# Issue order of the high and low weight products inside each eight-tile block of the streamed matmul loop

A Trainium2 kernel in Tile, reviewed for correctness before it was run.

## The reference

~~~python
import math
import jax
import jax.numpy as jnp
from jax import lax
import numpy as np
D_MODEL = 2048
BATCH = 1
SEQ = 256
DEPTH = 1
GRID_W = 64
HEAD_DIM = 128
NA_HEADS = 4
NA_WIN_R = 8
NA_WIN_C = 16
DA_HEADS = 4
DA_QK_DIM = 64
DA_V_DIM = 2 * DA_QK_DIM
DA_BLOCK = 128
GDN_HEADS = 8
GDN_DK = 128
GDN_DV = 128
GDN_CONV = 5
GDN_CHUNK = 64
N_BRANCHES = 3
FFN_HIDDEN = (((8 * D_MODEL + 2) // 3 + 255) // 256) * 256
RMS_EPS = 1e-6
NA_W = NA_HEADS * HEAD_DIM
DA_QK_W = DA_HEADS * 2 * DA_QK_DIM
DA_V_W = DA_HEADS * DA_V_DIM
GDN_K_W = GDN_HEADS * GDN_DK
GDN_V_W = GDN_HEADS * GDN_DV
GDN_CONV_CH = 2 * GDN_K_W + GDN_V_W
IN_SIZES = (NA_W, NA_W, NA_W, DA_QK_W, DA_QK_W, DA_V_W, GDN_K_W, GDN_K_W, GDN_V_W, GDN_V_W, 2 * GDN_HEADS, 2 * GDN_HEADS)
IN_WIDTH = sum(IN_SIZES)
kernel_name = "hybrid_natten_diffattn_gdn_block"
def _rms(x, g):
    xf = x.astype(jnp.float32)
    y = xf * lax.rsqrt(jnp.mean(xf * xf, axis=-1, keepdims=True) + RMS_EPS)
    return (y * g.astype(jnp.float32)).astype(x.dtype)
def _l2norm(x):
    xf = x.astype(jnp.float32)
    return xf * lax.rsqrt(jnp.sum(xf * xf, axis=-1, keepdims=True) + RMS_EPS)
def _split_cols(u):
    parts, start = [], 0
    for size in IN_SIZES:
        parts.append(u[..., start:start + size])
        start += size
    return parts
def _neighbourhood_attention(q, k, v, rpb):
    b, s, h, d = q.shape
    rows = s // GRID_W
    kr = min(NA_WIN_R, rows)
    kc = NA_WIN_C
    qg = q.reshape(b, rows, GRID_W, h, d)
    kg = k.reshape(b, rows, GRID_W, h, d)
    vg = v.reshape(b, rows, GRID_W, h, d)
    col = jnp.arange(GRID_W)
    col_start = jnp.clip(col - kc // 2, 0, GRID_W - kc)
    col_idx = col_start[:, None] + jnp.arange(kc)[None, :]
    col_bias_idx = col_idx - col[:, None] + (NA_WIN_C - 1)
    scale = d ** -0.5
    def row_block(args):
        q_row, r = args
        r_start = jnp.clip(r - kr // 2, 0, rows - kr)
        k_band = lax.dynamic_slice_in_dim(kg, r_start, kr, axis=1)
        v_band = lax.dynamic_slice_in_dim(vg, r_start, kr, axis=1)
        k_nb = k_band[:, :, col_idx]
        v_nb = v_band[:, :, col_idx]
        row_bias_idx = r_start + jnp.arange(kr) - r + (NA_WIN_R - 1)
        bias = rpb[:, row_bias_idx][:, :, col_bias_idx]
        sc = jnp.einsum('bwhd,brwchd->bhwrc', q_row, k_nb).astype(jnp.float32) * scale
        sc = sc + bias.transpose(0, 2, 1, 3)[None].astype(jnp.float32)
        p = jax.nn.softmax(sc.reshape(b, h, GRID_W, kr * kc), axis=-1).reshape(b, h, GRID_W, kr, kc)
        return jnp.einsum('bhwrc,brwchd->bwhd', p.astype(v.dtype), v_nb)
    out = lax.map(row_block, (jnp.moveaxis(qg, 1, 0), jnp.arange(rows)))
    return jnp.moveaxis(out, 0, 1).reshape(b, s, h, d)
def _diff_attention(q, k, v, lam, lam_init, subln_g):
    b, s, h, _, dq = q.shape
    nblk = s // DA_BLOCK
    scale = dq ** -0.5
    slopes = jnp.asarray([2.0 ** (-8.0 * (i + 1) / h) for i in range(h)], dtype=jnp.float32)
    kpos = jnp.arange(s)
    qb = jnp.moveaxis(q.reshape(b, nblk, DA_BLOCK, h, 2, dq), 1, 0)
    def block(args):
        q_blk, i = args
        qpos = i * DA_BLOCK + jnp.arange(DA_BLOCK)
        dist = jnp.abs(qpos[:, None] - kpos[None, :]).astype(jnp.float32)
        alibi = -slopes[:, None, None] * dist[None]
        sc = jnp.einsum('bqhcd,bkhcd->bhcqk', q_blk, k).astype(jnp.float32) * scale + alibi[None, :, None]
        p = jax.nn.softmax(sc, axis=-1)
        a = p[:, :, 0] - lam * p[:, :, 1]
        return jnp.einsum('bhqk,bkhd->bqhd', a.astype(v.dtype), v)
    o = lax.map(block, (qb, jnp.arange(nblk)))
    o = jnp.moveaxis(o, 0, 1).reshape(b, s, h, v.shape[-1])
    return _rms(o, subln_g) * (1.0 - lam_init)
def _short_conv(x, w):
    ch = x.shape[-1]
    return lax.conv_general_dilated(
        x, w[:, None, :].astype(x.dtype), window_strides=(1,),
        padding=[(GDN_CONV // 2, GDN_CONV // 2)],
        dimension_numbers=('NWC', 'WIO', 'NWC'), feature_group_count=ch)
def _chunk_gated_delta(q, k, v, beta, g):
    b, h, s, dk = q.shape
    dv = v.shape[-1]
    C = GDN_CHUNK
    n = s // C
    q = q.reshape(b, h, n, C, dk)
    k = k.reshape(b, h, n, C, dk)
    v = v.reshape(b, h, n, C, dv)
    beta = beta.reshape(b, h, n, C)
    gc = jnp.cumsum(g.reshape(b, h, n, C), axis=-1)
    tri_incl = jnp.tril(jnp.ones((C, C), dtype=bool))
    tri_strict = jnp.tril(jnp.ones((C, C), dtype=bool), -1)
    decay = jnp.exp(jnp.where(tri_incl, gc[..., :, None] - gc[..., None, :], -jnp.inf))
    kb = k * beta[..., None]
    a = jnp.where(tri_strict, jnp.einsum('bhnid,bhnjd->bhnij', kb, k) * decay, 0.0)
    eye = jnp.eye(C, dtype=jnp.float32)
    t = lax.linalg.triangular_solve(eye + a, jnp.broadcast_to(eye, a.shape),
                                    left_side=True, lower=True, unit_diagonal=True)
    u = jnp.einsum('bhnij,bhnjd->bhnid', t, v * beta[..., None])
    w = jnp.einsum('bhnij,bhnjd->bhnid', t, kb * jnp.exp(gc)[..., None])
    qg = q * jnp.exp(gc)[..., None]
    a_intra = jnp.einsum('bhnid,bhnjd->bhnij', q, k) * decay
    k_tail = k * jnp.exp(gc[..., -1:] - gc)[..., None]
    g_last = jnp.exp(gc[..., -1])
    def step(state, inp):
        u_i, w_i, qg_i, ai_i, kt_i, gl_i = inp
        v_new = u_i - jnp.einsum('bhcd,bhde->bhce', w_i, state)
        o = jnp.einsum('bhcd,bhde->bhce', qg_i, state) + jnp.einsum('bhij,bhje->bhie', ai_i, v_new)
        state = state * gl_i[..., None, None] + jnp.einsum('bhcd,bhce->bhde', kt_i, v_new)
        return state, o
    xs = tuple(jnp.moveaxis(z, 2, 0) for z in (u, w, qg, a_intra, k_tail, g_last))
    _, o = lax.scan(step, jnp.zeros((b, h, dk, dv), jnp.float32), xs)
    return jnp.moveaxis(o, 0, 2).reshape(b, h, s, dv)
def _gated_deltanet(q, k, v, z, beta_logit, alpha_logit, conv_w, a_log, dt_bias, norm_g):
    b, s, _ = q.shape
    hh = GDN_HEADS
    qkv = jax.nn.silu(_short_conv(jnp.concatenate([q, k, v], axis=-1), conv_w))
    q, k, v = qkv[..., :GDN_K_W], qkv[..., GDN_K_W:2 * GDN_K_W], qkv[..., 2 * GDN_K_W:]
    q = (_l2norm(q.reshape(b, s, hh, GDN_DK)) * GDN_DK ** -0.5).transpose(0, 2, 1, 3)
    k = _l2norm(k.reshape(b, s, hh, GDN_DK)).transpose(0, 2, 1, 3)
    v = v.reshape(b, s, hh, GDN_DV).astype(jnp.float32).transpose(0, 2, 1, 3)
    beta = jax.nn.sigmoid(beta_logit.astype(jnp.float32).reshape(b, s, 2, hh))
    g = -jnp.exp(a_log.astype(jnp.float32)) * jax.nn.softplus(
        alpha_logit.astype(jnp.float32).reshape(b, s, 2, hh) + dt_bias.astype(jnp.float32))
    beta = beta.transpose(2, 0, 3, 1)
    g = g.transpose(2, 0, 3, 1)
    o_f = _chunk_gated_delta(q, k, v, beta[0], g[0])
    o_b = jnp.flip(_chunk_gated_delta(jnp.flip(q, 2), jnp.flip(k, 2), jnp.flip(v, 2),
                                      jnp.flip(beta[1], -1), jnp.flip(g[1], -1)), 2)
    o = (o_f + o_b).transpose(0, 2, 1, 3).astype(z.dtype)
    o = _rms(o, norm_g) * jax.nn.silu(z.reshape(b, s, hh, GDN_DV))
    return o.reshape(b, s, GDN_V_W)
def setup_inputs(seed: int = 0) -> dict:
    key = jax.random.key(seed)
    ks = jax.random.split(key, 32)
    f32 = jnp.float32
    L, D = DEPTH, D_MODEL
    def nrm(k, shape, scale):
        return jax.random.normal(k, shape, f32) * scale
    dt = jnp.exp(jax.random.uniform(ks[18], (L, 2, GDN_HEADS), f32, math.log(1e-3), math.log(1e-1)))
    return {
        "x": nrm(ks[0], (BATCH, SEQ, D), 1.0),
        "c": nrm(ks[1], (BATCH, D), 1.0),
        "ada_w": nrm(ks[2], (L, D, 6 * D), 0.5 * D ** -0.5),
        "ada_b": nrm(ks[3], (L, 6 * D), 0.02),
        "norm1_g": 1.0 + nrm(ks[4], (L, D), 0.02),
        "norm2_g": 1.0 + nrm(ks[5], (L, D), 0.02),
        "w_in": nrm(ks[6], (L, D, IN_WIDTH), D ** -0.5),
        "gate_w": nrm(ks[7], (L, D, N_BRANCHES * D), D ** -0.5),
        "gate_b": nrm(ks[8], (L, N_BRANCHES * D), 0.1),
        "na_qnorm_g": 1.0 + nrm(ks[9], (L, HEAD_DIM), 0.02),
        "na_knorm_g": 1.0 + nrm(ks[10], (L, HEAD_DIM), 0.02),
        "na_rpb": nrm(ks[11], (L, NA_HEADS, 2 * NA_WIN_R - 1, 2 * NA_WIN_C - 1), 0.1),
        "da_qnorm_g": 1.0 + nrm(ks[12], (L, DA_QK_DIM), 0.02),
        "da_knorm_g": 1.0 + nrm(ks[13], (L, DA_QK_DIM), 0.02),
        "da_lambda": nrm(ks[14], (L, 4, DA_QK_DIM), 0.1),
        "da_subln_g": 1.0 + nrm(ks[15], (L, DA_V_DIM), 0.02),
        "gdn_conv_w": nrm(ks[16], (L, GDN_CONV, GDN_CONV_CH), GDN_CONV ** -0.5),
        "gdn_a_log": jnp.log(jax.random.uniform(ks[17], (L, 2, GDN_HEADS), f32, 1.0, 16.0)),
        "gdn_dt_bias": dt + jnp.log(-jnp.expm1(-dt)),
        "gdn_norm_g": 1.0 + nrm(ks[19], (L, GDN_DV), 0.02),
        "w_branch_a": nrm(ks[20], (L, NA_W, D), NA_W ** -0.5),
        "w_branch_b": nrm(ks[21], (L, DA_V_W, D), DA_V_W ** -0.5),
        "w_branch_c": nrm(ks[22], (L, GDN_V_W, D), GDN_V_W ** -0.5),
        "w_out": nrm(ks[23], (L, D, D), D ** -0.5),
        "ffn_w1": nrm(ks[24], (L, D, FFN_HIDDEN), D ** -0.5),
        "ffn_w3": nrm(ks[25], (L, D, FFN_HIDDEN), D ** -0.5),
        "ffn_w2": nrm(ks[26], (L, FFN_HIDDEN, D), FFN_HIDDEN ** -0.5),
    }
def reference(x, c, ada_w, ada_b, norm1_g, norm2_g, w_in, gate_w, gate_b,
              na_qnorm_g, na_knorm_g, na_rpb, da_qnorm_g, da_knorm_g, da_lambda, da_subln_g,
              gdn_conv_w, gdn_a_log, gdn_dt_bias, gdn_norm_g,
              w_branch_a, w_branch_b, w_branch_c, w_out, ffn_w1, ffn_w3, ffn_w2):
    b, s, d = x.shape
    for l in range(DEPTH):
        mod = jax.nn.silu(c) @ ada_w[l] + ada_b[l]
        sh1, sc1, gt1, sh2, sc2, gt2 = jnp.split(mod[:, None, :], 6, axis=-1)
        h = _rms(x, norm1_g[l]) * (1.0 + sc1) + sh1
        (na_q, na_k, na_v, da_q, da_k, da_v,
         gd_q, gd_k, gd_v, gd_z, gd_beta, gd_alpha) = _split_cols(h @ w_in[l])
        ya = _neighbourhood_attention(
            _rms(na_q.reshape(b, s, NA_HEADS, HEAD_DIM), na_qnorm_g[l]),
            _rms(na_k.reshape(b, s, NA_HEADS, HEAD_DIM), na_knorm_g[l]),
            na_v.reshape(b, s, NA_HEADS, HEAD_DIM), na_rpb[l]).reshape(b, s, NA_W)
        lam_init = 0.8 - 0.6 * math.exp(-0.3 * l)
        lp = da_lambda[l].astype(jnp.float32)
        lam = jnp.exp(jnp.sum(lp[0] * lp[1])) - jnp.exp(jnp.sum(lp[2] * lp[3])) + lam_init
        yb = _diff_attention(
            _rms(da_q.reshape(b, s, DA_HEADS, 2, DA_QK_DIM), da_qnorm_g[l]),
            _rms(da_k.reshape(b, s, DA_HEADS, 2, DA_QK_DIM), da_knorm_g[l]),
            da_v.reshape(b, s, DA_HEADS, DA_V_DIM), lam, lam_init, da_subln_g[l]).reshape(b, s, DA_V_W)
        yc = _gated_deltanet(gd_q, gd_k, gd_v, gd_z, gd_beta, gd_alpha,
                             gdn_conv_w[l], gdn_a_log[l], gdn_dt_bias[l], gdn_norm_g[l])
        gates = jax.nn.sigmoid(h @ gate_w[l] + gate_b[l]).reshape(b, s, N_BRANCHES, d)
        merged = (gates[:, :, 0] * (ya @ w_branch_a[l])
                  + gates[:, :, 1] * (yb @ w_branch_b[l])
                  + gates[:, :, 2] * (yc @ w_branch_c[l]))
        x = x + gt1 * (merged @ w_out[l])
        h2 = _rms(x, norm2_g[l]) * (1.0 + sc2) + sh2
        x = x + gt2 * ((jax.nn.silu(h2 @ ffn_w1[l]) * (h2 @ ffn_w3[l])) @ ffn_w2[l])
    return x
_drawn_inputs = setup_inputs
def setup_inputs(seed=0):
    import zlib
    import numpy as np
    out = dict(_drawn_inputs(seed))
    spreads = {}
    factors = {'norm1_g': 8.0,
     'norm2_g': 8.0,
     'gate_b': 8.0,
     'na_qnorm_g': 8.0,
     'na_knorm_g': 8.0,
     'na_rpb': 8.0,
     'da_qnorm_g': 8.0,
     'da_knorm_g': 8.0,
     'da_lambda': 5.346,
     'da_subln_g': 8.0,
     'gdn_norm_g': 8.0}
    for name, (base, spread) in spreads.items():
        noise = np.random.default_rng([zlib.crc32(name.encode()), seed]).standard_normal(out[name].shape)
        drawn = base * np.exp(spread * noise) if base else spread * noise
        out[name] = jnp.asarray(drawn.astype(out[name].dtype))
    for name, factor in factors.items():
        out[name] = (out[name] * factor).astype(out[name].dtype)
    return out
~~~

## The kernel before

This version passed the check below.

Parts that the change does not touch are left out, as marked.

~~~python
import numpy as np
import concourse.bass as bass
from concourse import mybir
F32 = mybir.dt.float32
F32R = mybir.dt.float32r
AF = mybir.ActivationFunctionType
ALU = mybir.AluOpType
AX = mybir.AxisListType
PSUM = bass.MemoryType.PSUM
P = 128
T = 256
D = 2048
KT = 16
EPS = 1e-6
LAM_INIT = 0.2
K1, K2, NW, WIDE = 4, 8, 16, 8
ADA_1, ADA_OVER = 21, 6
WARM, WARM_2 = 3, 14
NPAGE, NHALF = 31, 4
SHORT = 8
ADA_AT, ADA_MID = 9, (64, 84)
W = dict(col=4, tok=3, kn=6, s=2, sm=12, sm2=22, pt=5, av=3, gs=21, gt=5, dec=3, prep=3, a=8, x0=9,
         l1=8, l2=6, l3=10, kv=18, uu=6, sw=5, so=6, go=2, conv=2, z=9, sqn=8, pgn=1, sqd=8, pgd=2,
         sqo=8, pgo=1, sqg=8, pgg=7, sqf=18, pgf=8, fin=4, wa=2, wb=2, wt=3, wd=3, wk=2)
SET_LNEXP = "natural_log_exp_and_others"
SET_SILU = "silu_and_others"
SET_SIGM = "sigmoid_and_others"
WIN_ORDER = ["n%d" % i for i in range(12)]
for _i in range(12):
    WIN_ORDER += ["c%d" % (2 * _i), "d%d" % _i, "c%d" % (2 * _i + 1)]
WIN_ORDER += ["z%d" % i for i in range(8)] + ["ba"]
V_ADAB, V_G1, V_G2, V_GB, V_CW = 0, 96, 112, 128, 176
V_NAQ, V_NAK, V_DAQ, V_DAK, V_SUB, V_GN, V_ALOG, V_DTB = range(296, 304)
V_N = 304
C_ID, C_TRIF, C_TRIB, C_XOR, C_RAMP, C_BLK = 0, 128, 256, 384, 384 + 7 * 128, 768 + 7 * 128
C_N = C_BLK + P
def stream_plan():
    groups, order = [], []
    def add(new, wide=0):
        base = len(groups)
        groups.extend(new)
        for i in range(len(new[0][1]) if wide else 0):
            order.extend((base + g, i) for g in range(wide))
        for g in range(wide, len(new)):
            order.extend((base + g, i) for i in range(len(new[g][1])))
    def add_in(part, ns, k0, k1, wide=0):
        add([(("in", part, n), [("win", k, n) for k in range(k0, k1)]) for n in ns], wide)
    n_in = len(WIN_ORDER)
    add_in(0, range(NW), 0, K1, NW)
    add_in(0, range(NW, 2 * NW), 0, K2, NW)
    add_in(1, range(NW), K1, K2)
    add_in(0, range(2 * NW, n_in), 0, K2)
    add_in(2, range(n_in), K2, KT, WIDE)
    add([(("ga", n), [("gate", k, n) for k in range(16)]) for n in range(16)])
    add([(("pa", n), [("wa", k, n) for k in range(4)]) for n in range(16)])
    for n in range(16):
        add([(("gb", n), [("gate", k, 16 + n) for k in range(16)]),
             (("pb", n), [("wb", k, n) for k in range(4)])])
    add([(("gc", n), [("gate", k, 32 + n) for k in range(16)]) for n in range(16)])
    add([(("pc", n), [("wc", k, n) for k in range(8)]) for n in range(16)])
    add([(("out", n), [("wout", k, n) for k in range(16)]) for n in range(16)], 4)
    add([((w, n), [("w" + w[1], k, n) for k in range(16)]) for n in range(44) for w in ("f1", "f3")], 4)
    add([(("f2", n), [("w2", k, n) for k in range(44)]) for n in range(16)])
    return groups, order
def ada_plan():
    return [[k, 16 + k] for k in range(16)] + [[16 * sec + k for k in range(16)] for sec in (2, 3, 4, 5)]
def hybrid_kernel(tc, xT, wst, ada, vec, crow, cst, nab, lamv, out):
    nc = tc.nc
    from contextlib import ExitStack
    es = ExitStack()
    pool = lambda name, bufs, **k: es.enter_context(tc.tile_pool(name=name, bufs=bufs, **k))
    one = pool("one", 1)
    rawp = pool("raw", 6)
    whl = pool("whl", 3)
    mtp = pool("mt", 3)
    pgp = pool("pg", NPAGE)
    ps = pool("ps", 4, space=PSUM)
    side_es = ExitStack()
    sdp = side_es.enter_context(tc.tile_pool(name="sdp", bufs=1))
    sdp2 = side_es.enter_context(tc.tile_pool(name="cv", bufs=2))
    hpp = side_es.enter_context(tc.tile_pool(name="hp", bufs=NHALF))
    uid = [0]
    def nm(s):
        uid[0] += 1
        return "%s_%d" % (s, uid[0])
    def page(name, dt=F32, p=None):
        return (p or pgp).tile([P, 1024], dt, tag="pg", name=nm(name))
    def half(name, dt=F32):
        return hpp.tile([P, 512], dt, tag="hp", name=nm(name))
    def quarter(name):
        return mtp.tile([P, T], F32, tag="mt", name=nm(name))
    def quarter2(name):
        return late[0].tile([P, T], F32, tag="q2", name=nm(name))
    def psd():
        return ps.tile([P, 512], F32, tag="sd", name=nm("sd"))
    def pmm():
        return ps.tile([P, 512], F32, tag="mm", name=nm("mm"))
    def small(name, w, p=None):
        return (p or one).tile([P, w], F32, name=nm(name))
    V = nc.vector
    prev = {}
    def chain(name, i):
        if prev.get(name) is not None:
            tc.add_manual_dep(i.ins, prev[name].ins.name, nosync, reason="order")
        prev[name] = i
        return i
    pin = {"dve": True, "act": True}
    def ordered(name, f):
        def g(*a, **k):
            i = f(*a, **k)
            if pin[name]:
                chain(name, i)
            return i
        return g
    act, copy = ordered("act", nc.scalar.activation), ordered("act", nc.scalar.copy)
    def mm(*a, **k):
        return chain("pe", nc.tensor.matmul(*a, **k))
    def transpose(*a):
        return chain("pe", nc.tensor.transpose(*a))
    tt, stt, ts = (ordered("dve", f) for f in (V.tensor_tensor, V.scalar_tensor_tensor, V.tensor_scalar))
    nosync = mybir.DependencyInfo(mybir.DependencyClass.NoSync, mybir.DependencyReason.DATA)
    phase = {"gate": None, "ins": []}
    def special(i):
        if phase["gate"] is not None:
            tc.add_manual_dep(i.ins, phase["gate"].ins.name, nosync, reason="table phase")
        phase["ins"].append(i)
        return i
    def new_phase(name):
        g = nc.scalar.preload_act_table_set(name)
        for i in phase["ins"]:
            tc.add_manual_dep(g.ins, i.ins.name, nosync, reason="table phase")
        if phase["gate"] is not None:
            tc.add_manual_dep(g.ins, phase["gate"].ins.name, nosync, reason="table phase")
        phase["gate"], phase["ins"] = g, []
    def sact(*a, **k):
        return special(act(*a, **k))
    sb = small("sb", D)
    crs = [page("cr")[0:1, :] for _ in range(2)]
    for u in range(2):
        nc.sync.dma_start(crs[u], crow[:, u * 1024:(u + 1) * 1024])
    new_phase(SET_SILU)
    vt = small("vec", V_N)
    nc.scalar.dma_start(vt, vec)
    om = small("om", 2 * P)
    ONE, MEAN = om[:, :P], om[:, P:]
    V.memset(MEAN, 1.0 / P)
    V.memset(ONE, 1.0)
    ct = small("cst", C_N, sdp)
    IDN = ct[:, C_ID:C_ID + P]
    MEAN1 = MEAN[:, 0:1]
    BLK, TRIF, TRIB = ct[:, C_BLK:C_BLK + P], ct[:, C_TRIF:C_TRIF + P], ct[:, C_TRIB:C_TRIB + P]
    eps = small("eps", 1)
    V.memset(eps, EPS)
    def col(i):
        return vt[:, i:i + 1]
    xpg = []
    def load_x():
        t = page("x")
        nc.sync.dma_start(t, xT[len(xpg)])
        xpg.append(t)
    load_x()
    load_x()
    def tile_of(pages, k):
        return pages[k // 4][:, (k % 4) * T:(k % 4 + 1) * T]
    for u in range(2):
        sact(crs[u], crs[u], AF.Silu)
    sqs = []
    def squares():
        sqs.append(page("sq"))
        act(sqs[-1], xpg[len(sqs) - 1], AF.Square)
    for u in range(4):
        pt = psd()
        mm(pt, ONE[0:1, :], crs[u // 2][:, (u % 2) * 512:(u % 2 + 1) * 512], start=True, stop=True)
        copy(sb[:, u * 512:(u + 1) * 512], pt)
        if u < 2:
            squares()
    mod = small("mod", 96)
    part = small("part", 192)
    aplan = ada_plan()
    apos = {}
    for cols in aplan:
        for c in cols:
            apos[c] = len(apos)
    def ada_units(gi):
        cols = aplan[gi]
        def unit(c, u):
            raw = rawp.tile([P, 1024], F32, tag="raw", name=nm("araw"))
            nc.sync.dma_start(raw, ada[apos[c], u])
            i = stt(raw, raw, 1.0, sb[:, u * 1024:(u + 1) * 1024], op0=ALU.mult, op1=ALU.mult,
                    accum_out=part[:, 96 * u + c:96 * u + c + 1])
            if gi == K1:
                tc.add_manual_dep(i.ins, first_h[0].ins.name, nosync, reason="first h")
            if c == cols[-1] and u == 1:
                ns = 1 if cols[-1] - cols[0] == len(cols) - 1 and len(cols) > 2 else 2
                k0, w = cols[0] % 16, len(cols) // ns
                c3 = lambda t, o: t[:, o + cols[0] - k0:o + cols[0] - k0 + 16 * ns].rearrange(
                    "p (s k) -> p s k", s=ns)[:, :, k0:k0 + w]
                tt(c3(mod, 0), c3(part, 0), c3(part, 96), op=ALU.add)
                tt(c3(mod, 0), c3(mod, 0), c3(vt, V_ADAB), op=ALU.add)
        return [lambda c=c, u=u: unit(c, u) for u in range(2) for c in cols]
    a0 = ada_units(0)
    for u in a0[:2]:
        u()
    load_x()
    load_x()
    for u in a0[2:]:
        u()
    new_phase(SET_LNEXP)
    rstd = small("rstd", T)
    def finish_rms(pt, dst):
        v, y = quarter("v"), quarter("y")
        sact(dst, pt[:, :T], AF.Ln, bias=eps, scale=1.0 / 16)
        ts(v, pt[:, :T], 1.0 / 16, EPS, op0=ALU.mult, op1=ALU.add)
        sact(dst, dst, AF.Exp, scale=-0.5)
        yield
        tt(y, dst, dst, op=ALU.mult)
        stt(y, y, -0.5, v, op0=ALU.mult, op1=ALU.mult)
        stt(dst, y, 1.5, dst, op0=ALU.add, op1=ALU.mult)
    pt = psd()
    for j in range(4):
        if j > 1:
            squares()
        for i in range(4):
            mm(pt[:, :T], MEAN, sqs[j][:, i * T:(i + 1) * T], start=(j + i == 0), stop=(j == 3 and i == 3))
    first_rms = finish_rms(pt, rstd)
    G = small("G", 32)
    def make_g(ks, scl, g, goff):
        k0, w = ks[0], len(ks)
        stt(G[:, goff + k0:goff + k0 + w], mod[:, scl + k0:scl + k0 + w], 1.0,
            vt[:, g + k0:g + k0 + w], op0=ALU.add, op1=ALU.mult)
    def pair(pages, k):
        return pages[k // 2][:, (k % 2) * 512:(k % 2) * 512 + 512]
    def hi_of(pages, k):
        return pages[k // 2][:, (k % 2) * 512:(k % 2) * 512 + T]
    def lo_of(pages, k):
        return pages[k // 2][:, (k % 2) * 512 + T:(k % 2) * 512 + 512]
    def make_h(hp, pages, ks, r, sh, goff):
        for k in ks:
            t = quarter("ht")
            s = mod[:, sh + k:sh + k + 1]
            stt(t, tile_of(pages, k), G[:, goff + k:goff + k + 1], r, op0=ALU.mult, op1=ALU.mult)
            hi = hi_of(hp, k)
            act(hi, t, AF.Identity, bias=s)
            i = stt(lo_of(hp, k), t, s, hi.bitcast(F32), op0=ALU.add, op1=ALU.subtract)
        return i
    def split(pages, k, src):
        copy(hi_of(pages, k), src)
        tt(lo_of(pages, k), src, hi_of(pages, k).bitcast(F32), op=ALU.subtract)
    def split2(pg, src):
        v, s = pg.rearrange("p (k f t) -> p k f t", k=2, f=2), src.rearrange("p (k t) -> p k t", k=2)
# ... lines 251 to 256 left out
    def first_units(k):
        def last():
            make_g([k], 16, V_G1, 0)
            first_h[0] = make_h(hp, xpg, [k], rstd, 0, 0)
        return (ada_units(k) if k else []) + [last]
    U = {}
    def upage(key):
        if key not in U:
            U[key] = page("u" + key)
        return U[key]
    def u_of(n):
        name = WIN_ORDER[n]
        if name == "ba":
            if "ba" not in U:
                U["ba"] = small("ba", T, sdp)
            return U["ba"]
# ... lines 273 to 275 left out
    def rms_cols(u, ones, st):
# ... lines 277 to 290 left out
        yield W["col"]
    def rms_page(u, ones, g, kind, newton=False):
        sq, r = page("sq"), page("r")
        act(sq, u, AF.Square)
# ... lines 295 to 449 left out
    def conv_side(page_i):
        u = U["c%d" % page_i]
        for i in range(4):
            t = page_i * 4 + i
            src = u[:, i * T:(i + 1) * T]
            a = sdp2.tile([P, T], F32, tag="cv", name=nm("cv"))
# ... lines 456 to 519 left out
    def gdn_decay(hg, c):
# ... lines 521 to 530 left out
        tb = half("tb")
        if ("d1", hg) not in gd:
            for name in ("d1", "d2", "qg"):
                gd[(name, hg)] = page(name)
# ... lines 535 to 537 left out
        tt(three(tb[:]), three(pb[:]), cb, op=ALU.subtract)
        sact(qs, pf if c == 1 else pb, AF.Exp)
        yield W["wd"]
        tt(d2, d1, tb, op=ALU.min)
# ... lines 542 to 547 left out
    def gdn_prep(hg, c):
# ... lines 549 to 568 left out
        A = d1
# ... lines 570 to 578 left out
    def sel(t, b, i=None):
        a = t[:]
        n, off = (256 // b, a.offset) if i is None else (64 // b, a.offset + i * P)
        return bass.AP(a.tensor, off, [list(a.ap[0]), [2 * b, n], [512 + b, 2], [1, b]])
    def nat(t, b):
        return t.rearrange("p (n f b) -> p n f b", f=2, b=b)
    def gdn_inverse(hg, c):
        A = gd.pop(("A", hg, c))
        X, Y = page("X"), page("Y")
# ... lines 588 to 624 left out
    def gdn_tokens(hg, c):
# ... lines 626 to 634 left out
        for i in range(4):
            transpose(pv[:, i * P:(i + 1) * P], blk(v, i), IDN)
        o1, o2 = (0, 8) if c == 0 else (8, 0)
        kk, vb = page("kk"), page("vb")
        e = bcast(gd["ekt"][:, c * 16 + o1 + hg * 4:c * 16 + o1 + hg * 4 + 4], 4)
        b = bcast(gd["beg"][:, c * 16 + o2 + hg * 4:c * 16 + o2 + hg * 4 + 4], 4)
        tt(three(kk[:, :512]), three(pk[:]), e, op=ALU.mult)
        tt(three(kk[:, 512:]), three(pk[:]), b, op=ALU.mult)
        b1, b2 = (bf, bb) if c == 0 else (bb, bf)
        tt(three(vb[:, :512]), three(pv[:]), b1, op=ALU.mult)
        tt(three(vb[:, 512:]), three(pv[:]), b2, op=ALU.mult)
        gd[("kk", hg, c)], gd[("vb", hg, c)] = kk, vb
        yield W["kv"]
    def gdn_first(hg, c):
        Y, vb, kk = gd.pop(("Y", hg, c)), gd.pop(("vb", hg, c)), gd.pop(("kk", hg, c))
        y1, y2 = (512, 0) if c == 0 else (0, 512)
        uu, sw = page("uu"), page("sw")
        for j, y in ((0, y1), (1, y2)):
# ... lines 653 to 670 left out
    def gdn_second(hg):
# ... lines 672 to 681 left out
        for c in range(2):
            uu, so, kq = gd.pop(("uu", hg, c)), gd[("sw", hg, 1 - c)], gd.pop(("kq", hg, c))
            qg = gd[("qg", hg)]
            k1, k2 = (0, 512) if c == 0 else (512, 0)
            pt = psd()
            for i in range(4):
                d = pt[:, i * P:(i + 1) * P]
                mm(d, uu[:, i * P:(i + 1) * P], kq[:, k1 + i * P:k1 + (i + 1) * P], start=True, stop=False)
                mm(d, uu[:, 512 + i * P:512 + (i + 1) * P], kq[:, k2 + i * P:k2 + (i + 1) * P], start=False, stop=False)
                mm(d, so[:, i * P:(i + 1) * P], qg[:, c * 512 + i * P:c * 512 + (i + 1) * P], start=False, stop=True)
            copy(o4[:, :, c, :], three(pt[:]))
            yield W["go"]
# ... lines 694 to 707 left out
    def both(*gens):
        left = [[0, g] for g in gens]
        while left:
            for e in left:
                e[0] -= 1
            e = min(left, key=lambda e: e[0])
            if e[0] <= 0:
                w = next(e[1], "end")
                if w == "end":
                    left.remove(e)
                    continue
                e[0] = w or 2
            yield 1
    def gdn_early():
# ... lines 722 to 747 left out
    pause = [0]
    def run_side():
        pause[0] -= 1
        while side and pause[0] <= 0:
            w = next(side[0], "end")
            if w == "end":
                side.pop(0)
                continue
            pause[0] = w or 2
    def flush():
        while side:
            pause[0] = 0
            run_side()
    plan, order = stream_plan()
    tiles = [(g, i, i == len(plan[g][1]) - 1) for g, i in order]
    nhalf = len(tiles) // 8
    raws, convs, loaded = {}, {}, set()
    def load(hx):
        if hx in loaded or hx >= nhalf:
            return
        loaded.add(hx)
        t = rawp.tile([P, 1024], F32, tag="raw", name=nm("raw"))
        nc.sync.dma_start(t, wst[hx])
        raws[hx] = t
    def conv_hi(hx):
        load(hx)
        a = whl.tile([P, 1024], F32R, tag="wh", name=nm("wh"))
        b = whl.tile([P, 1024], F32R, tag="wl", name=nm("wl"))
        copy(a, raws[hx])
        convs[hx] = (a, b)
    def conv_lo(hx):
        a, b = convs[hx]
        tt(b, raws.pop(hx), a.bitcast(F32), op=ALU.subtract)
    def conv(hx):
        if hx in convs or hx >= nhalf:
            return
        conv_hi(hx)
        conv_lo(hx)
    gstate = {}
    todo = []
    late = []
    pages = {}
    x2 = []
    def operands(key):
        t = key[0]
        if t in ("in", "ga", "gb", "gc"):
            return hp
        if t == "pa":
            return ydict["a"]
        if t == "pb":
            return ydict["b"]
        if t == "pc":
            return ydict["c0"] + ydict["c1"]
        if t == "out":
            return pages["m"]
        if t in ("f1", "f3"):
            return pages["h2"]
        return pages["hid"]
    def gate_page(name, n):
        l = pages.setdefault(name, [])
        if n // 4 == len(l):
            l.append(page(name))
        return tile_of(l, n)
    def rpages(name, n):
        l = pages.setdefault(name, [])
        if n // 2 == len(l):
            l.append(page(name, F32R))
        return l
    def evac(key, p):
        t, n = key[0], key[-1]
        q = None
        if p.shape[-1] > T:
            p, q = p[:, :T], p[:, T:]
        def whole(name):
            if q is None:
                return p
            r = quarter(name)
            copy(r, p)
            tt(r, r, q, op=ALU.add)
            return r
        if t == "in":
            u = u_of(n)
            if key[1] == 0:
                copy(u, p)
            else:
                tt(u, u, p, op=ALU.add)
            if q is not None:
                tt(u, u, q, op=ALU.add)
        elif t in ("ga", "gc"):
            g = gate_page(t, n)
            act(g, p, AF.Identity, bias=col(V_GB + n + (0 if t == "ga" else 32)))
            tt(g, g, q, op=ALU.add)
        elif t == "gb":
            pages["gb"] = whole("gb")
            sact(pages["gb"], pages["gb"], AF.Sigmoid, bias=col(V_GB + 16 + n))
        elif t == "pa":
            m, r = tile_of(pages["ga"], n), whole("pa")
            tt(m, m, r, op=ALU.mult)
        elif t == "pb":
            g, m, r = pages["gb"], tile_of(pages["ga"], n), whole("pb")
            tt(g, g, r, op=ALU.mult)
            tt(m, m, g, op=ALU.add)
        elif t == "pc":
            g, m, r = tile_of(pages["gc"], n), tile_of(pages["ga"], n), whole("pc")
            tt(g, g, r, op=ALU.mult)
            tt(m, m, g, op=ALU.add)
            split(rpages("m", n), n, m)
        elif t == "out":
            x1 = tile_of(x2, n)
            stt(x1, whole("po"), mod[:, 32 + n:33 + n], x1, op0=ALU.mult, op1=ALU.add)
            sq = quarter2("sq") if n == 0 else quarter("sq2")
            act(sq, x1, AF.Square)
            if n == 0:
                pages["sq"] = sq
            elif n < 15:
                tt(pages["sq"], pages["sq"], sq, op=ALU.add)
            else:
                pages["ss"] = psd()
                mm(pages["ss"][:, :T], MEAN, pages["sq"], start=True, stop=False)
                mm(pages["ss"][:, :T], MEAN, sq, start=False, stop=True)
                if WARM_2:
                    pt = psd()
                    for i in range(WARM_2):
                        mm(pt, pages["m"][0][:, :P], pages["m"][0][:, :512], start=True, stop=True)
        elif t == "f1":
            s = whole("sl")
            sact(s, s, AF.Silu)
            pages["sl%d" % n] = s
        elif t == "f3":
            s, r = pages.pop("sl%d" % n), whole("f3")
            tt(s, s, r, op=ALU.mult)
            split(rpages("hid", n), n, s)
        elif t == "f2":
            x1 = tile_of(x2, n)
            stt(x1, whole("p2"), mod[:, 80 + n:81 + n], x1, op0=ALU.mult, op1=ALU.add)
            nc.scalar.dma_start(out[n], x1)
    def before(key):
        t, n = key[0], key[-1]
        if t == "in" and n == 0 and key[1] == 2:
            V.tensor_copy(ct[:, 0:1], mod[:, 0:1])
            nc.sync.dma_start(ct, cst)
        if t == "ga" and n == 0:
            xpg.clear()
        if t == "pa" and n == 0:
            flush()
            new_phase(SET_SIGM)
            for pgt in pages["ga"]:
                sact(pgt, pgt, AF.Sigmoid)
            side.append(gdn_main())
        if t == "pc" and n == 0:
            flush()
            new_phase(SET_SIGM)
            for pgt in pages["gc"]:
                sact(pgt, pgt, AF.Sigmoid)
            for j in range(4):
                tl = page("x")
                nc.sync.dma_start(tl, xT[j])
                x2.append(tl)
        if t == "pc" and n == 0:
            new_phase(SET_LNEXP)
        if t == "out" and n == 0:
            side_es.close()
            late.append(pool("late", 4))
        if t == "f1" and n == 0:
            for _ in finish_rms(pages["ss"], rstd):
                pass
            pages["h2"] = [page("h2", F32R, late[0]) for _ in range(4)] + [page("h2", F32R) for _ in range(4)]
            new_phase(SET_SILU)
            make_g(range(16), 64, V_G2, 16)
            todo.extend([lambda k=k: make_h(pages["h2"], x2, [k], rstd, 48, 16) for k in range(16)])
            for k in range(4):
                todo.pop(0)()
    def after(key):
        t, n = key[0], key[-1]
        if t == "in" and key[1] == 2:
            name = WIN_ORDER[n]
            if name == "n11":
                side.append(na_side())
            elif name == "c3":
                side.append(to_phase(SET_SILU))
            elif name == "ba":
                side.append(z_side())
                side.append(to_phase(SET_LNEXP))
                side.append(both(da_side(), gdn_early()))
            if name[0] == "c" and int(name[1:]) % 4 == 3:
                side.append(conv_side(int(name[1:]) // 4))
    first = {}
    for i, (gi, _, _) in enumerate(tiles):
        first.setdefault(plan[gi][0], i // 8)
    hooks = {}
    def spread(units, c0, c1):
        for i, u in enumerate(units):
            hooks.setdefault(c0 + i * (c1 - c0) // len(units), []).append(u)
    ns = 16
    units = lambda k0, k1: [u for k in range(k0, k1) for u in first_units(k)]
    c1 = K1 * NW // 8
    spread(units(K1, K2), c1, ADA_1)
    spread(units(K2, KT), ADA_1, first[("in", 2, 0)] + ADA_OVER)
    rest = [u for i in range(3) for u in ada_units(ns + i)]
    spread(rest[:ADA_MID[0]], first[("ga", ADA_AT)], first[("gc", 0)])
    spread(rest[ADA_MID[0]:ADA_MID[1]], first[("gc", 0)], first[("pc", 0)])
    spread(rest[ADA_MID[1]:], first[("out", 0)], first[("out", 12)])
    spread(ada_units(ns + 3), first[("f1", 2)], first[("f2", 0)])
    def open_bank(n, times=1):
        pt = pmm() if n % 4 == 0 else psd()
        for i in range(times):
            mm(pt, zero[:, :P], zero, start=(i == 0), stop=False)
        return pt
    opened = [open_bank(n, WARM) for n in range(0, NW, 2)]
    LA = 2
    for hx in range(nhalf):
        for _ in range(min(2, len(todo))):
            todo.pop(0)()
        for u in hooks.get(hx, []):
            u()
        if hx % 2 == 0 and hx // 2 + 1 < K1:
            conv(hx)
            if hx == 0:
                next(first_rms)
                conv_hi(1)
                next(first_rms, None)
                first_units(0)[0]()
                conv_lo(1)
                pin["dve"] = pin["act"] = False
            conv(hx + 1)
            for u in first_units(hx // 2 + 1):
                u()
        for i in range(hx, hx + LA + 1):
            conv(i)
        if hx >= 2 * K1 - 2:
            load(hx + LA + 1)
            load(hx + LA + 2)
        wh, wl = convs.pop(hx)
        for j in range(8):
            gi, ki, last = tiles[hx * 8 + j]
            key, tl = plan[gi]
            shared = key[0] == "in" and key[1] == 0 and key[2] < 2 * NW
            short = len(tl) <= SHORT
            alone = key[0] == "in" and key[1] == 2 and key[2] < WIDE and key[2] % 2
            if ki == 0:
                before(key)
                if not shared:
                    gstate[gi] = (psd() if alone else pmm(), 0 if short else None)
                elif key[2] % 2 == 0:
                    gstate[gi] = (opened.pop(0) if opened else open_bank(key[2]), 0)
                else:
                    gstate[gi] = (gstate[gi - 1][0], T)
            pt, o = gstate[gi]
            pt = pt if o is None else pt[:, o:o + T]
            a, k = operands(key), tl[ki][1]
            w = slice(j * P, (j + 1) * P)
            if shared:
                mm(pt, wh[:, w], hi_of(a, k), start=False, stop=False)
                mm(pt, wh[:, w], lo_of(a, k), start=False, stop=False)
                mm(pt, wl[:, w], hi_of(a, k), start=False, stop=(last and o > 0))
            elif short:
                mm(pt, wh[:, w], hi_of(a, k), start=(ki == 0), stop=False)
                mm(pt, wh[:, w], lo_of(a, k), start=False, stop=False)
                mm(pt, wl[:, w], hi_of(a, k), start=False, stop=last)
            else:
                mm(pt, wh[:, w], pair(a, k), start=(ki == 0), stop=False)
                mm(pt[:, T:], wl[:, w], hi_of(a, k), start=False, stop=last)
            if last:
                for g in ([gi - 1, gi] if o else [] if shared else [gi]):
                    pt, o = gstate.pop(g)
                    evac(plan[g][0], pt if o is None else pt[:, o:o + T])
                    after(plan[g][0])
            run_side()
    es.close()
def pack(inputs):
    f = {k: np.asarray(v) for k, v in inputs.items()}
    f32 = np.float32
    r = {}
    r["xT"] = np.ascontiguousarray(
        f["x"][0].T.reshape(4, 4, P, T).transpose(0, 2, 1, 3).reshape(4, P, 1024))
    win = f["w_in"][0]
    o = np.cumsum([0, 512, 512, 512, 512, 512, 512, 1024, 1024, 1024, 1024, 16, 16])
    ba = np.zeros((D, P), f32)
    ba[:, 0:16] = win[:, o[10]:o[11]]
    ba[:, 32:48] = win[:, o[11]:o[12]]
    part = {"c": win[:, o[6]:o[9]], "z": win[:, o[9]:o[10]], "n": win[:, :o[3]], "d": win[:, o[3]:o[6]]}
    cols = np.concatenate([ba if n == "ba" else part[n[0]][:, int(n[1:]) * P:(int(n[1:]) + 1) * P]
                           for n in WIN_ORDER], axis=1)
    ws = {"win": cols, "gate": f["gate_w"][0], "wa": f["w_branch_a"][0], "wb": f["w_branch_b"][0],
          "wc": f["w_branch_c"][0], "wout": f["w_out"][0], "w1": f["ffn_w1"][0], "w3": f["ffn_w3"][0],
          "w2": f["ffn_w2"][0]}
    groups, order = stream_plan()
    tl = [groups[g][1][i] for g, i in order]
    wst = np.empty((len(tl) // 8, P, 8, P), f32)
    for i, (w, k, n) in enumerate(tl):
        wst[i // 8, :, i % 8, :] = ws[w][k * P:(k + 1) * P, n * P:(n + 1) * P]
    r["wst"] = wst.reshape(len(tl) // 8, P, 1024)
    order = [c for cs in ada_plan() for c in cs]
    aw = f["ada_w"][0].reshape(2, 1024, 96, P)[:, :, order]
    r["ada"] = np.ascontiguousarray(aw.transpose(2, 0, 3, 1))
    r["crow"] = np.ascontiguousarray(f["c"][0].reshape(1, D))
    vec = np.zeros((P, V_N), f32)
    vec[:, V_ADAB:V_ADAB + 96] = f["ada_b"][0].reshape(96, P).T
    vec[:, V_G1:V_G1 + 16] = f["norm1_g"][0].reshape(16, P).T
    vec[:, V_G2:V_G2 + 16] = f["norm2_g"][0].reshape(16, P).T
    vec[:, V_GB:V_GB + 48] = f["gate_b"][0].reshape(48, P).T
    vec[:, V_CW:V_CW + 120] = f["gdn_conv_w"][0].reshape(5, 24, P).transpose(2, 1, 0).reshape(P, 120)
    vec[:, V_NAQ] = f["na_qnorm_g"][0]
    vec[:, V_NAK] = f["na_knorm_g"][0]
    vec[:, V_DAQ] = np.tile(f["da_qnorm_g"][0], 2)
    vec[:, V_DAK] = np.tile(f["da_knorm_g"][0], 2)
    vec[:, V_SUB] = f["da_subln_g"][0]
    vec[:, V_GN] = f["gdn_norm_g"][0]
    vec[32:48, V_ALOG] = f["gdn_a_log"][0].reshape(16)
    vec[32:48, V_DTB] = f["gdn_dt_bias"][0].reshape(16)
    r["vec"] = vec
    i = np.arange(P)
    cst = np.zeros((P, C_N), f32)
    cst[:, C_ID:C_ID + P] = np.eye(P)
    cst[:, C_BLK:C_BLK + P] = (i[:, None] // 64 == i[None] // 64) / 64.0
    cst[:, C_TRIF:C_TRIF + P] = i[:, None] <= i[None]
    cst[:, C_TRIB:C_TRIB + P] = i[:, None] >= i[None]
    for l in range(7):
        cst[:, C_XOR + l * P:C_XOR + (l + 1) * P] = ((i[:, None] >> l) ^ (i[None] >> l)) == 1
    cst[:, C_RAMP:C_RAMP + 384] = np.abs(i[:, None] + 128 - np.arange(384)[None])
    r["cst"] = cst
    tok = np.arange(T)
    row, cl = tok // 64, tok % 64
    st = np.clip(cl - 8, 0, 48)
    dr = row[None] - row[:, None] + 7
    dc = cl[None] - cl[:, None]
    ok = (cl[None] >= st[:, None]) & (cl[None] < st[:, None] + 16)
    b = f["na_rpb"][0][:, dr, np.clip(dc + 15, 0, 30)]
    b = np.where(ok[None], b, f32(-1e30)).astype(f32)
    r["nab"] = np.ascontiguousarray(b.reshape(2, 2, 2, P, T).transpose(0, 3, 1, 2, 4).reshape(2, P, 1024))
    r["lamv"] = np.ascontiguousarray(np.broadcast_to(f["da_lambda"][0].reshape(1, 256), (P, 256)))
    return r
_NAMES = ["xT", "wst", "ada", "vec", "crow", "cst", "nab", "lamv"]
def kernel(**inputs):
    import concourse.bacc as _bacc
    import concourse.tile as _tile
    from concourse.bass_utils import run_bass_kernel_spmd as _run
    arrays = pack(inputs)
    nc = _bacc.Bacc("TRN2", target_bir_lowering=False, num_devices=1)
    args = [nc.dram_tensor(n, arrays[n].shape, F32, kind="ExternalInput").ap() for n in _NAMES]
    args.append(nc.dram_tensor("out", (16, P, T), F32, kind="ExternalOutput").ap())
    with _tile.TileContext(nc) as tc:
        hybrid_kernel(tc, *args)
    r = _run(nc, [arrays], core_ids=[0])
    got = np.asarray(r.results[0]["out"])
    return np.ascontiguousarray(got.reshape(D, T).T).reshape(1, T, D)
~~~

## The change

The streamed matmul loop multiplies each weight tile in two parts: a product with the rounded weights `wh` and a correction with the remainder `wl`. The change splits these into `product(j, rest)` calls and takes their sequence within a block of eight tiles from a table `ORDERS`. From the fifth FFN column (`("f1", 4)`) onward, every sixth block uses one of six alternative sequences in rotation, and all other blocks keep the old alternating one. A per-group count `done` replaces the last-tile test, so a group closes and is evacuated after its final product, whichever kind that is.

~~~diff
--- before.py
+++ after.py
@@ -16,8 +16,13 @@
 K1, K2, NW, WIDE = 4, 8, 16, 8
 ADA_1, ADA_OVER = 21, 6
 WARM, WARM_2 = 3, 14
 NPAGE, NHALF = 31, 4
+TURN = 6
+ALT = [(j, h) for j in range(8) for h in (0, 1)]
+by = lambda n: [(j, h) for h in (0, 1) for j in range(n)] + ALT[2 * n:]
+ORDERS = [ALT, [(0, 0), (0, 1), (1, 1), (1, 0)] + ALT[4:], by(2), by(3), by(4), by(8),
+          [(0, 0), (1, 0)] + [e for j in range(6) for e in ((j, 1), (j + 2, 0))] + [(6, 1), (7, 1)]]
 SHORT = 8
 ADA_AT, ADA_MID = 9, (64, 84)
 W = dict(col=4, tok=3, kn=6, s=2, sm=12, sm2=22, pt=5, av=3, gs=21, gt=5, dec=3, prep=3, a=8, x0=9,
          l1=8, l2=6, l3=10, kv=18, uu=6, sw=5, so=6, go=2, conv=2, z=9, sqn=8, pgn=1, sqd=8, pgd=2,
@@ -954,8 +959,13 @@
             mm(pt, zero[:, :P], zero, start=(i == 0), stop=False)
         return pt
     opened = [open_bank(n, WARM) for n in range(0, NW, 2)]
     LA = 2
+    done = {}
+    f0 = first[("f1", 4)]
+    def turn(hx):
+        r = hx - f0
+        return 0 if r < 0 or r % TURN else 1 + r // TURN % (len(ORDERS) - 1)
     for hx in range(nhalf):
         for _ in range(min(2, len(todo))):
             todo.pop(0)()
         for u in hooks.get(hx, []):
@@ -977,15 +987,15 @@
         if hx >= 2 * K1 - 2:
             load(hx + LA + 1)
             load(hx + LA + 2)
         wh, wl = convs.pop(hx)
-        for j in range(8):
+        def product(j, rest):
             gi, ki, last = tiles[hx * 8 + j]
             key, tl = plan[gi]
             shared = key[0] == "in" and key[1] == 0 and key[2] < 2 * NW
             short = len(tl) <= SHORT
             alone = key[0] == "in" and key[1] == 2 and key[2] < WIDE and key[2] % 2
-            if ki == 0:
+            if ki == 0 and not rest:
                 before(key)
                 if not shared:
                     gstate[gi] = (psd() if alone else pmm(), 0 if short else None)
                 elif key[2] % 2 == 0:
@@ -995,25 +1005,29 @@
             pt, o = gstate[gi]
             pt = pt if o is None else pt[:, o:o + T]
             a, k = operands(key), tl[ki][1]
             w = slice(j * P, (j + 1) * P)
-            if shared:
-                mm(pt, wh[:, w], hi_of(a, k), start=False, stop=False)
-                mm(pt, wh[:, w], lo_of(a, k), start=False, stop=False)
-                mm(pt, wl[:, w], hi_of(a, k), start=False, stop=(last and o > 0))
-            elif short:
-                mm(pt, wh[:, w], hi_of(a, k), start=(ki == 0), stop=False)
-                mm(pt, wh[:, w], lo_of(a, k), start=False, stop=False)
-                mm(pt, wl[:, w], hi_of(a, k), start=False, stop=last)
+            done[gi] = done.get(gi, 0) + 1
+            end = done[gi] == 2 * len(tl)
+            if shared or short:
+                if rest:
+                    mm(pt, wl[:, w], hi_of(a, k), start=False, stop=(last and o > 0) if shared else end)
+                else:
+                    mm(pt, wh[:, w], hi_of(a, k), start=(short and not shared and ki == 0), stop=False)
+                    mm(pt, wh[:, w], lo_of(a, k), start=False, stop=False)
+            elif rest:
+                mm(pt[:, T:], wl[:, w], hi_of(a, k), start=False, stop=end)
             else:
-                mm(pt, wh[:, w], pair(a, k), start=(ki == 0), stop=False)
-                mm(pt[:, T:], wl[:, w], hi_of(a, k), start=False, stop=last)
-            if last:
+                mm(pt, wh[:, w], pair(a, k), start=(ki == 0), stop=end)
+            if end:
                 for g in ([gi - 1, gi] if o else [] if shared else [gi]):
                     pt, o = gstate.pop(g)
                     evac(plan[g][0], pt if o is None else pt[:, o:o + T])
                     after(plan[g][0])
-            run_side()
+        for j, rest in ORDERS[turn(hx)]:
+            product(j, rest)
+            if rest:
+                run_side()
     es.close()
 def pack(inputs):
     f = {k: np.asarray(v) for k, v in inputs.items()}
     f32 = np.float32
~~~

## The check

The check is the build for the chip, then a run in the instruction-level simulator with its race detector on. The run must end, and the outputs must be finite and agree with the reference within bounds. The ways it can end:

A. it passes
B. a data race: two accesses to the same memory (SBUF, PSUM or DRAM) that nothing orders, a PSUM bank conflict among them
C. a semaphore race: a wait that different increments can meet, or an increment or clear that is not ordered with a wait and can change what the wait sees
D. deadlock or hang: instructions wait on each other for ever, whether the build finds the cycle, the simulator stops, or the run times out
E. NaN or inf turns up in an output or on the way
F. wrong values: finite, but they differ from the reference by more than the check allows
G. a read of memory that was never written or still holds another tile's data, or an access out of bounds
H. the build refuses the kernel: no space, an operand or instruction that the hardware rules do not allow, or a check of the builder such as low-precision accumulation
I. the chip stops the program with an error

## The review, before the run

**Highest risk: a correction issued before its group is opened.** `gstate[gi]` is created only under `if ki == 0 and not rest`, and `start` sits only on the main product. `ORDERS[1]` issues (1,1) before (1,0). If tile j=1 of such a block had ki=0, the build would stop on a missing key. The `by(n)` and skewed orders could also interleave two groups across a boundary. This has to be settled by counting.

Tiles before the FFN: 64+128+64+200+456 for "in", then 256, 64, 320, 256, 128, 256. The total is 2192, which is block 274 exactly. Groups f1/f3 0 and 1 are interleaved over 64 tiles; later groups take 16 tiles in sequence. `("f1", 4)` is the ninth group, so it starts at tile 2320 and `f0` = 290.

**f1/f3, blocks 290 to 449.** Turned blocks lie at offset 6m, which is even, and each group fills two blocks. A turned block therefore holds ki 0..7 of one group. (0,0) is first in every order, so the bank is opened with `start=True` over all 512 columns before anything else. Order 1 swaps only ki=1. No group ends in these blocks.

**f2, blocks 450 to 537, 44 tiles per group.** Turned blocks are s = 2, 8, ..., 86 past 450. Their first ki is 8s mod 44: 16, 20, 24, 28, 32, 36, 40, 0, 4, 8, 12, 16, 20, 24, 28. The order indices are 4, 5, 6, 1, 2, 3, 4, 5, 6, 1, 2, 3, 4, 5, 6.
- s=32 covers ki 36..43 with `by(3)`. Its tail is alternating, so the last product is (7,1) and the group closes there.
- s=38 covers ki 40..43 and then ki 0..3 of the next group, with `by(4)`. The first group's eight products end at (3,1). It is evacuated, then (4,0) opens the next group.
- s=44 covers ki 0..7 with `by(8)`. (0,0) opens the group first.
- Order 1 falls on ki starts 28 and 8, so j=1 is never ki=0.

**Completeness of the orders.** Each list has 16 entries with every (j, h) once. `by(8)` adds `ALT[16:]`, which is empty. The skewed list emits mains 0 and 1, six correction/main pairs, then (6,1) and (7,1). `done[gi]` reaches `2 * len(tl)` exactly once per group.

**PSUM written bits.** The opening main product covers both halves; corrections add to `pt[:, T:]`. No product after the first carries `start`, so sums commute apart from fp32 rounding. The PSUM page of the Trainium skill says a product without the first flag accumulates where the bit is set, and it is set here in every order.

**Unchanged paths.** Blocks before 290 use `ALT`. For shared groups `start` is False, and the stop expression parses as `(last and o > 0) if shared else end`. For other short groups `start` is `ki == 0`. Evacuation for o=T still takes `[gi - 1, gi]`, after the even group's products. In `ALT`, `end` can be true only on the correction, so main products keep stop False.

**Ordering and races.** Every product goes through `chain("pe", ...)`, so PE order equals issue order. Evacuation is emitted after the closing product, and Tile tracks its read of the bank.

**Slots.** `conv(hx)` to `conv(hx+2)` fill three `wh` and three `wl` slots. The oldest slot's readers, those of block hx-1, were all issued before. Reordering inside a block moves no allocation, so no new slot cycle arises.

**Python scoping.** `product` is called in the iteration that defines it, so `wh`, `wl` and `hx` are current. The loop rebinds the outer `rest`, but `spread` has already consumed its slices. `pt, o = gstate.pop(g)` rebinds locals after the list of groups has been built.

**Side work.** `run_side()` still runs eight times per block, and `side` was flushed before "pc".

**Least trusted place:** the (1,1),(1,0) order, which is safe only through the block alignment counted above.

A 95%, B 1%, C 0.5%, D 1%, E 0.3%, F 1%, G 0.4%, H 0.6%, I 0.2%

Forecast: A.

## The result

The version passed the check. It also gave the right result on a Trainium2 chip.

## Why

The change keeps the same set of products. It alters only the order in which they are issued within some eight-tile blocks, so three things must still hold: a group is opened before it is used, it is closed after its last product, and each operand slot outlives its readers.

**Opening.** `gstate[gi]` is made under `if ki == 0 and not rest`, and only the main product carries `start=(ki == 0)`. A correction issued first would find no entry. Among the orders, only `[(0, 0), (0, 1), (1, 1), (1, 0)] + ALT[4:]` puts a correction before its own main product, and only at j=1.

The tiles before the FFN number 2192, so the FFN starts at block 274. `("f1", 4)` is eight groups of 16 tiles later, at tile 2320, so `f0` is 290. From there, `f1` and `f3` groups start at j=0. `f2` starts at tile 3600, and its groups of 44 tiles start at j=0 or j=4. So j=1 is never ki=0 in any block that `turn` can reach, and the swap touches only a group that is already open.

The choice of `f0` carries weight. With `first[("f1", 0)]` it would have been block 274, where four groups are interleaved. That block would take the swapped order at r=0. Its j=1 tile is the first tile of `("f3", 0)`, so `pt, o = gstate[gi]` would have raised a missing key at build time. This was not run.

**Closing.** `end = done[gi] == 2 * len(tl)` is true once per group, because each order names every (j, h) pair once. After `f0`, two turned blocks contain a group's end.

Block 482 holds ki 36..43 and uses `by(3)`; its last product is (7, 1). Block 488 holds ki 40..43 and then ki 0..3 of the next group, and uses `by(4)`. There the first group closes at (3, 1) and (4, 0) opens the next, as in the alternating order. Had the code tested `last` alone, the main product of the last tile would have triggered `evac` and popped the group before its correction (not run).

**PSUM contents.** The opening product `mm(pt, wh[:, w], pair(a, k), start=(ki == 0), stop=end)` covers all 512 columns. Corrections add to `pt[:, T:]`. The page "PSUM — Partial Sum Buffer" of the Trainium skill says that a product without the first flag accumulates where the written bit is set. The opener sets it on every column used, so later order changes only fp32 rounding.

**Earlier paths.** Before block 290 `turn` returns 0 and `ALT` reproduces the old sequence. The split keeps the old flags: the first main product of a short, unshared group and the main product of a long group start at ki 0, no product of a shared group starts, and the corrections of shared groups stop on `(last and o > 0)`.

**Order and slots.** `mm` passes through `chain("pe", ...)`, so PE follows issue order. `conv` still fills `wh` and `wl` in the same sequence, and `conv(hx+2)` takes the slots of block hx-1, all of whose readers were already issued. `pmm()` calls come in the same sequence too, so banks rotate as before.

The pass shows that the orders work where they fall. It does not show how they behave in the interleaved blocks or under another `TURN`. No timing is shown, and no margin against the bounds.

## On a chip

A simulator pass leaves open what the PSUM written bits hold from a previous kernel on that core, since the page "PSUM — Partial Sum Buffer" says they persist across executes and loads. By the code, each group in the reordered blocks opens with `start=(ki == 0)` over the whole bank, so it does not depend on that state. The chip run gave the right result as well.

## The review in hindsight

The review was right. The deciding step was to turn the table into numbers: `f0` = 290, the f2 starts `8s mod 44`, and the order index at each turned block. That showed "j=1 is never ki=0" and that the two group ends in turned blocks, at s=32 and s=38, both close after their last correction.

The step is sound but narrower than it could be. It relies on which order falls on which block. Groups after `f0` begin only at j=0 or j=4, so the swapped order finds its group open on every one of those blocks, whichever of them `turn` selects. Every order also lists each (j, h) pair once, so `done` reaches `2 * len(tl)` at a group's last product wherever that falls, which settles closing without the per-block list.

The review also did not say what the choice of `("f1", 4)` protects against: the interleaved blocks 274 to 281, in the first of which the same order would have met an unopened group.

## What to carry to other kernels

When products of an accumulation group are reordered, check that the product carrying the start flag still comes first; here it also covers every column that later products add to. Check that the group is read out only after its last product by count, not after its last tile. Work out where group boundaries fall inside a block, because an order that is safe in sequential blocks can fail where groups are interleaved. Confirm that each order lists every product exactly once.
